# Rescheduling of next-job slot preparation and scatter-row bookkeeping in the MoE expert loop (Pool, Vector and Tensor engines)

A Trainium2 kernel in raw Bass, reviewed for correctness before it was run.

## The reference

~~~python
import jax, jax.numpy as jnp
from jax import lax
import numpy as np
D_MODEL = 1024
BATCH = 1
SEQ = 512
DEPTH = 1
HEAD_DIM = 64
A_Q_HEADS = 6
A_KV_HEADS = 2
A_GROUPS = A_Q_HEADS // A_KV_HEADS
B_Q_HEADS = 6
B_KV_HEADS = 2
B_GROUPS = B_Q_HEADS // B_KV_HEADS
M_HEADS = 4
N_MEM = 256
GRID_W = 64
Q_BLOCK = 128
WINDOW = 128
ROPE_THETA = 10000.0
N_BRANCHES = 3
N_EXPERTS = 32
TOP_K = 4
D_EXPERT = D_MODEL
SWIGLU_ALPHA = 1.702
SWIGLU_LIMIT = 7.0
MOE_BLOCK = 128
EPS = 1e-6
A_Q = A_Q_HEADS * HEAD_DIM
A_KV = A_KV_HEADS * HEAD_DIM
B_Q = B_Q_HEADS * HEAD_DIM
B_KV = B_KV_HEADS * HEAD_DIM
M_Q = M_HEADS * HEAD_DIM
GATE_W = N_BRANCHES * D_MODEL
IN_WIDTH = A_Q + 2 * A_KV + B_Q + 2 * B_KV + M_Q + GATE_W
kernel_name = "hybrid_gated_gqa_window_memory_moe_encoder"
def rmsnorm(x, g):
    xf = x.astype(jnp.float32)
    y = xf * lax.rsqrt(jnp.mean(xf * xf, axis=-1, keepdims=True) + EPS)
    return (y * g.astype(jnp.float32)).astype(x.dtype)
def rope(x, pos):
    d = x.shape[-1]
    inv = ROPE_THETA ** (-jnp.arange(0, d, 2, dtype=jnp.float32) / d)
    ang = pos.astype(jnp.float32)[:, None] * inv[None, :]
    cos, sin = jnp.cos(ang), jnp.sin(ang)
    xf = x.astype(jnp.float32)
    x1, x2 = xf[..., : d // 2], xf[..., d // 2:]
    return jnp.concatenate([x1 * cos - x2 * sin, x2 * cos + x1 * sin], axis=-1).astype(x.dtype)
def axial_rope(x, rows, cols):
    half = x.shape[-1] // 2
    return jnp.concatenate([rope(x[..., :half], rows), rope(x[..., half:], cols)], axis=-1)
def heads_q(t, kv, g):
    b, s, _ = t.shape
    return t.reshape(b, s, kv, g, HEAD_DIM).transpose(0, 2, 3, 1, 4)
def heads_kv(t, kv):
    b, s, _ = t.shape
    return t.reshape(b, s, kv, HEAD_DIM).transpose(0, 2, 1, 3)
def merge_heads(o):
    b, kv, g, s, d = o.shape
    return o.transpose(0, 3, 1, 2, 4).reshape(b, s, kv * g * d)
def global_gqa(q, k, v):
    b, kv, g, s, d = q.shape
    nb = s // Q_BLOCK
    scale = d ** -0.5
    qb = jnp.moveaxis(q.reshape(b, kv, g, nb, Q_BLOCK, d), 3, 0)
    def block(qi):
        sc = jnp.einsum('bkgqd,bksd->bkgqs', qi, k).astype(jnp.float32) * scale
        p = jax.nn.softmax(sc, axis=-1).astype(v.dtype)
        return jnp.einsum('bkgqs,bksd->bkgqd', p, v)
    o = lax.map(block, qb)
    return jnp.moveaxis(o, 0, 3).reshape(b, kv, g, s, d)
def window_gqa_sink(q, k, v, sink):
    b, kv, g, s, d = q.shape
    nb = s // Q_BLOCK
    scale = d ** -0.5
    pad = ((0, 0), (0, 0), (Q_BLOCK, Q_BLOCK), (0, 0))
    kp = jnp.pad(k, pad).reshape(b, kv, nb + 2, Q_BLOCK, d)
    vp = jnp.pad(v, pad).reshape(b, kv, nb + 2, Q_BLOCK, d)
    band = lambda t: jnp.concatenate([t[:, :, :-2], t[:, :, 1:-1], t[:, :, 2:]], axis=3)
    kw, vw = band(kp), band(vp)
    qb = q.reshape(b, kv, g, nb, Q_BLOCK, d)
    sc = jnp.einsum('bkgnqd,bknsd->bkgnqs', qb, kw).astype(jnp.float32) * scale
    blk = jnp.arange(nb)[:, None, None] * Q_BLOCK
    qpos = blk + jnp.arange(Q_BLOCK)[None, :, None]
    kpos = blk - Q_BLOCK + jnp.arange(3 * Q_BLOCK)[None, None, :]
    valid = (jnp.abs(kpos - qpos) <= WINDOW) & (kpos >= 0) & (kpos < s)
    sc = jnp.where(valid, sc, jnp.finfo(jnp.float32).min)
    sink_col = jnp.broadcast_to(sink.astype(jnp.float32).reshape(1, kv, g, 1, 1, 1), sc.shape[:-1] + (1,))
    p = jax.nn.softmax(jnp.concatenate([sc, sink_col], axis=-1), axis=-1)[..., :-1]
    o = jnp.einsum('bkgnqs,bknsd->bkgnqd', p.astype(v.dtype), vw)
    return o.reshape(b, kv, g, s, d)
def memory_attention(q, km, vm):
    scale = q.shape[-1] ** -0.5
    sc = jnp.einsum('bhsd,bhnd->bhsn', q, km).astype(jnp.float32) * scale
    p = jax.nn.softmax(sc, axis=-1).astype(vm.dtype)
    return jnp.einsum('bhsn,bhnd->bhsd', p, vm)
def moe(h, w_router, b_router, w_gu, b_gu, w_down, b_down):
    bn, s, d = h.shape
    t = bn * s
    ht = h.reshape(t, d)
    logits = (ht @ w_router + b_router).astype(jnp.float32)
    top_v, top_i = lax.top_k(logits, TOP_K)
    gate = jax.nn.softmax(top_v, axis=-1)
    a = t * TOP_K
    flat_e = top_i.reshape(a)
    flat_tok = jnp.repeat(jnp.arange(t, dtype=jnp.int32), TOP_K)
    flat_w = gate.reshape(a)
    order = jnp.argsort(flat_e)
    se = flat_e[order]
    counts = jnp.bincount(flat_e, length=N_EXPERTS)
    padded = (counts + MOE_BLOCK - 1) // MOE_BLOCK * MOE_BLOCK
    start = jnp.cumsum(counts) - counts
    pend = jnp.cumsum(padded)
    pstart = pend - padded
    dest = pstart[se] + jnp.arange(a) - start[se]
    p_rows = a + N_EXPERTS * MOE_BLOCK
    nb = p_rows // MOE_BLOCK
    row_tok = jnp.zeros((p_rows,), jnp.int32).at[dest].set(flat_tok[order])
    row_w = jnp.zeros((p_rows,), jnp.float32).at[dest].set(flat_w[order])
    blk_e = jnp.minimum(jnp.searchsorted(pend, jnp.arange(nb) * MOE_BLOCK, side='right'), N_EXPERTS - 1)
    xs = ht[row_tok].reshape(nb, MOE_BLOCK, d)
    def expert_block(args):
        xb, e = args
        gu = xb @ w_gu[e] + b_gu[e]
        g = jnp.minimum(gu[:, :D_EXPERT], SWIGLU_LIMIT)
        lin = jnp.clip(gu[:, D_EXPERT:], -SWIGLU_LIMIT, SWIGLU_LIMIT)
        act = g * jax.nn.sigmoid(SWIGLU_ALPHA * g) * (lin + 1.0)
        return act @ w_down[e] + b_down[e]
    ys = lax.map(expert_block, (xs, blk_e)).reshape(p_rows, d)
    y = jax.ops.segment_sum(ys * row_w[:, None].astype(ys.dtype), row_tok, num_segments=t)
    return y.reshape(bn, s, d)
def setup_inputs(seed: int = 0) -> dict:
    key = jax.random.key(seed)
    ks = jax.random.split(key, 24)
    f32 = jnp.float32
    w = lambda k, shape, fan_in: jax.random.normal(k, shape, f32) * fan_in ** -0.5
    gain = lambda k, shape: 1.0 + 0.02 * jax.random.normal(k, shape, f32)
    small = lambda k, shape, sc: sc * jax.random.normal(k, shape, f32)
    L = DEPTH
    return {
        "x": jax.random.normal(ks[0], (BATCH, SEQ, D_MODEL), f32),
        "mem": jax.random.normal(ks[1], (BATCH, N_MEM, D_MODEL), f32),
        "norm_mix": gain(ks[2], (L, D_MODEL)),
        "w_in": w(ks[3], (L, D_MODEL, IN_WIDTH), D_MODEL),
        "q_norm_a": gain(ks[4], (L, HEAD_DIM)),
        "k_norm_a": gain(ks[5], (L, HEAD_DIM)),
        "sink_b": small(ks[6], (L, B_Q_HEADS), 0.5),
        "norm_mem": gain(ks[7], (L, D_MODEL)),
        "w_mem_kv": w(ks[8], (L, D_MODEL, 2 * M_Q), D_MODEL),
        "w_branch_a": w(ks[9], (L, A_Q, D_MODEL), A_Q),
        "w_branch_b": w(ks[10], (L, B_Q, D_MODEL), B_Q),
        "w_branch_m": w(ks[11], (L, M_Q, D_MODEL), M_Q),
        "w_out": w(ks[12], (L, D_MODEL, D_MODEL), D_MODEL),
        "norm_ffn": gain(ks[13], (L, D_MODEL)),
        "w_router": w(ks[14], (L, D_MODEL, N_EXPERTS), D_MODEL),
        "b_router": small(ks[15], (L, N_EXPERTS), 0.01),
        "w_gate_up": w(ks[16], (L, N_EXPERTS, D_MODEL, 2 * D_EXPERT), D_MODEL),
        "b_gate_up": small(ks[17], (L, N_EXPERTS, 2 * D_EXPERT), 0.02),
        "w_down": w(ks[18], (L, N_EXPERTS, D_EXPERT, D_MODEL), D_EXPERT),
        "b_down": small(ks[19], (L, N_EXPERTS, D_MODEL), 0.02),
        "norm_final": gain(ks[20], (D_MODEL,)),
    }
def reference(x, mem, norm_mix, w_in, q_norm_a, k_norm_a, sink_b, norm_mem, w_mem_kv,
              w_branch_a, w_branch_b, w_branch_m, w_out, norm_ffn, w_router, b_router,
              w_gate_up, b_gate_up, w_down, b_down, norm_final):
    bn, s, d = x.shape
    n_rows = s // GRID_W
    pos = jnp.arange(s, dtype=jnp.int32)
    rows = jnp.repeat(jnp.arange(n_rows, dtype=jnp.int32), GRID_W, total_repeat_length=s)
    cols = pos % GRID_W
    widths = [A_Q, A_KV, A_KV, B_Q, B_KV, B_KV, M_Q]
    cuts, acc = [], 0
    for wd in widths:
        acc += wd
        cuts.append(acc)
    for l in range(DEPTH):
        h = rmsnorm(x, norm_mix[l])
        proj = h @ w_in[l]
        q_a, k_a, v_a, q_b, k_b, v_b, q_m, gates = jnp.split(proj, cuts, axis=-1)
        q_a = axial_rope(rmsnorm(heads_q(q_a, A_KV_HEADS, A_GROUPS), q_norm_a[l]), rows, cols)
        k_a = axial_rope(rmsnorm(heads_kv(k_a, A_KV_HEADS), k_norm_a[l]), rows, cols)
        y_a = merge_heads(global_gqa(q_a, k_a, heads_kv(v_a, A_KV_HEADS)))
        q_b = rope(heads_q(q_b, B_KV_HEADS, B_GROUPS), pos)
        k_b = rope(heads_kv(k_b, B_KV_HEADS), pos)
        y_b = merge_heads(window_gqa_sink(q_b, k_b, heads_kv(v_b, B_KV_HEADS), sink_b[l]))
        kv_m = rmsnorm(mem, norm_mem[l]) @ w_mem_kv[l]
        k_m, v_m = jnp.split(kv_m, 2, axis=-1)
        o_m = memory_attention(heads_kv(q_m, M_HEADS), heads_kv(k_m, M_HEADS), heads_kv(v_m, M_HEADS))
        y_m = o_m.transpose(0, 2, 1, 3).reshape(bn, s, M_Q)
        g_a, g_b, g_m = jnp.split(jax.nn.sigmoid(gates), N_BRANCHES, axis=-1)
        merged = g_a * (y_a @ w_branch_a[l]) + g_b * (y_b @ w_branch_b[l]) + g_m * (y_m @ w_branch_m[l])
        x = x + merged @ w_out[l]
        x = x + moe(rmsnorm(x, norm_ffn[l]), w_router[l], b_router[l], w_gate_up[l], b_gate_up[l],
                    w_down[l], b_down[l])
    return rmsnorm(x, norm_final)
_drawn_inputs = setup_inputs
def setup_inputs(seed=0):
    import zlib
    import numpy as np
    out = dict(_drawn_inputs(seed))
    spreads = {}
    factors = {'norm_mix': 3.018,
     'q_norm_a': 6.422,
     'k_norm_a': 7.023,
     'sink_b': 61.576,
     'norm_mem': 5.471,
     'b_gate_up': 18.361,
     'b_down': 21.312,
     'norm_final': 8.678,
     'norm_ffn': 4.428,
     'b_router': 6.634}
    for name, (base, spread) in spreads.items():
        noise = np.random.default_rng([zlib.crc32(name.encode()), seed]).standard_normal(out[name].shape)
        drawn = base * np.exp(spread * noise) if base else spread * noise
        out[name] = __import__('jax').numpy.asarray(drawn.astype(out[name].dtype))
    for name, factor in factors.items():
        out[name] = (out[name] * factor).astype(out[name].dtype)
    return out
~~~

## The kernel before

This version passed the check below.

Parts that the change does not touch are left out, as marked.

~~~python
from contextlib import ExitStack
import numpy as np
import concourse.bass as bass
from concourse import mybir
ALU = mybir.AluOpType
ACT = mybir.ActivationFunctionType
AX_X = mybir.AxisListType.X
F32 = mybir.dt.float32
F32R = mybir.dt.float32r
BF16 = mybir.dt.bfloat16
I32 = mybir.dt.int32
U32 = mybir.dt.uint32
P = 128
D = 1024
SEQ = 512
TB = SEQ // P
KD = D // P
N_MEM = 256
MB = N_MEM // P
HD = 64
N_Q = 6
GROUPS = 3
M_HEADS = 4
GRID_W = 64
EPS = 1e-6
SCALE = HD ** -0.5
MASKED = -1e30
N_EXP = 32
TOP_K = 4
ALPHA = 1.702
LIMIT = 7.0
SLOTS = 96
MAX_JOBS = (SEQ * TOP_K + N_EXP * (SLOTS - 1)) // SLOTS + 1
MOST_BLOCKS = -(-SEQ // SLOTS)
MIN_PAIRS = SEQ * TOP_K // SLOTS // 2
NJ = MAX_JOBS + MAX_JOBS % 2 + 1
QA, KA, VA = 0, 384, 512
QB, KB, VB = 640, 1024, 1152
QM, GATES = 1280, 1536
COLS = 512
UNIT = KD * COLS
W_ROPE = 4 * TB * HD
CONST_W = 3 * P + 8 + 2 * P
# ... lines 44 to 78 left out
def encoder_kernel(nc, x, mem, norm_mix, w_in, q_norm_a, k_norm_a, sink_b, norm_mem, w_mem_kv,
# ... lines 80 to 82 left out
    with ctx:
        KIB = 1024
        base = -(-nc.sbuf_base // 32) * 32
        ctx.enter_context(nc.sbuf_tensor("whole_sbuf", [P, (nc.sbuf_usable_end - base - 64) // 4], F32))
        def sb(name, shape, dt, at):
            return nc.alloc_sbuf_tensor_at(name, shape, dt, offset=base + at)
        def sem(name):
            return ctx.enter_context(nc.semaphore(name))
# ... lines 91 to 203 left out
        slot_miss = small("slot_miss", [SLOTS, 2], F32)
        slot_row = small("slot_row", [SLOTS, 2], I32)
        no_row = small("no_row", [SLOTS, 1], I32)
        sum_row = small("sum_row", [SLOTS, 2], I32)
        slot_gate = small("slot_gate", [SLOTS, 2], F32)
        job_table = small("job_table", [1, 2, 64], I32)
# ... lines 210 to 216 left out
        ps = ctx.enter_context(nc.psum_tensor("ps", [P, 8, 512], F32))
        h2_rows = nc.dram_tensor("h2_rows", (SEQ + SLOTS, D), F32).ap()
        x_rows = nc.dram_tensor("x_rows", (SEQ + SLOTS, D), F32).ap()
# ... lines 220 to 247 left out
        wl_pool = sem("wl_pool")
        gemm_ps = sem("gemm_ps")
        proj_done = sem("proj_done")
        rope_done = sem("rope_done")
# ... lines 252 to 300 left out
        slot_ready = sem("slot_ready")
        moe_chain = sem("moe_chain")
        xg_in = [sem(f"xg_in{i}") for i in range(2)]
        xt_ps = sem("xt_ps")
        xt_hi_done = sem("xt_hi_done")
        xt_lo_done = sem("xt_lo_done")
        g_ready = sem("g_ready")
        sg_ready = sem("sg_ready")
        act_clamped = sem("act_clamped")
        act_ready = sem("act_ready")
# ... lines 311 to 315 left out
        marked = sem("marked")
        rows_kept = sem("rows_kept")
        xf_in = [sem(f"xf_in{t}") for t in range(TB)]
        fgain_in = sem("fgain_in")
# ... lines 320 to 346 left out
        UNITS = 18
        BANK = [0 if u == 3 else 4 * (u % 2) for u in range(18)]
        UNIT_K = [KD] * 4 + [KD, 3, KD, 3, KD, 2] * 2 + [KD, KD]
        UNIT_TB = [TB, TB, TB, MB] + [TB] * 14
        GEMMS = [0]
# ... lines 352 to 360 left out
        def split_high(act, u):
            if u >= 2:
                act.wait_ge(gemm_ps, GEMMS[u - 1])
            for a, b in halves(u):
                act.wait_ge(*((first_in, 16) if u == a == 0 else (raw_in[u % 2], RAW_BASE[u])))
# ... lines 366 to 373 left out
        HEADS = [("a", GROUPS * g + j, g, j) for g in range(2) for j in range(GROUPS)]
        HEADS += [("m", m // 2 + GROUPS * (m % 2), m % 2, 6 + m // 2) for m in range(M_HEADS)]
        HEADS += [("b", GROUPS * g + j, g, GROUPS + j) for g in range(2) for j in range(GROUPS)]
        NH = len(HEADS)
        FIRST = {n: "amb".index(HEADS[n][0]) for n in range(NH) if n == 0 or HEADS[n][0] != HEADS[n - 1][0]}
        FIRST_B = M_HEADS + N_Q
        WIDTH = {"m": N_MEM, "a": SEQ, "b": 3 * P}
        PAIRS = (GROUPS, M_HEADS // 2, GROUPS)
        PREP_BANKS = [0, 4, 7, 11]
        PREP_LOW = [0, 4, 7, 11]
        PREP_HIGH = [0, 3, 5, 8]
# ... lines 385 to 389 left out
        PARTS, HALF = 12, UNIT // 2
        RAW_SLOTS, SPLIT_SLOTS = 8, 6
        LEAD = 4
# ... lines 393 to 405 left out
        POOL_PARTS = (1, 5, 9)
        DVE_PARTS = tuple(p for p in range(PARTS) if p not in POOL_PARTS)
        W1, G1 = 2 * UNITS, GEMMS[UNITS]
        def wait_low(eng, i, m):
            for parts, done, start in ((POOL_PARTS, wl_pool, LEAD - 2), (DVE_PARTS, wl_done, W1 - LEAD + 2)):
# ... lines 411 to 414 left out
        CHAIN, FIRST_CHAIN = 3, 1
        block = ctx.enter_context(nc.Block())
        @block.sync
        def _(sp):
# ... lines 419 to 437 left out
            for u in range(2, UNITS):
                load_unit(u)
                if u == 5:
                    sp.wait_ge(gemm_ps, GEMMS[4])
                    sp.dma_start(rope_b[:].rearrange("p a t d -> p (a t d)"), rope[:, W_ROPE // 2:]).then_inc(rope_b_in, 16)
            sp.wait_ge(y_ps, NH)
            sp.dma_start(ffn_gain[:], norm_ffn.to_broadcast([P, D])).then_inc(router_in, 16)
            sp.wait_ge(gemm_ps, GEMMS[16])
            sp.dma_start(router_w[:], w_router[0].rearrange("(k p) e -> p k e", p=P)).then_inc(router_in, 16)
            sp.dma_start(router_b[:], b_router[0].rearrange("(e a) -> e a", a=1)).then_inc(router_in, 16)
# ... lines 448 to 499 left out
        def _(act):
# ... lines 501 to 526 left out
            def take_proj(u, pieces, row=0):
                for t in range(UNIT_TB[u]):
                    if u == 0 and t == 2:
                        take_mem()
                    act.wait_ge(gemm_ps, GEMMS[u] + t + 1)
                    for dst, a, b in pieces(t):
                        src, n = ps[:, BANK[u] + t, a:b], b - a
# ... lines 534 to 582 left out
            prepare(0)
            act.wait_ge(gemm_ps, GEMMS[4])
            take_proj(3, lambda t: [(kv_mem[:, t, :], 0, COLS)], row=TB)
            exps(0)
# ... lines 587 to 606 left out
            for i in range(6):
                g = 4 + 2 * i
                for t in range(TB):
                    act.wait_ge(gemm_ps, GEMMS[g] + t + 1)
                    if i:
                        act.wait_ge(gated_done, TB * (i - 1) + t + 1)
# ... lines 613 to 618 left out
            def moe_high(i, m):
                wait_raw(act, i, m)
                if m >= SPLIT_SLOTS or not isinstance(i, int):
                    act.wait_ge(gemm_ps, i * (2 * PARTS) + (G1 + m - SPLIT_SLOTS + 1))
                nc.scalar.activation(half_of(wh, m, SPLIT_SLOTS), half_of(raw, m, RAW_SLOTS), ACT.Copy).then_inc(wh_done, 1)
            def square(t):
# ... lines 625 to 631 left out
            def take_h2(t):
# ... lines 633 to 635 left out
                nc.scalar.activation(h2_t[:, 0:4, :], ps[:, 0, :].rearrange("p (k m) -> p k m", k=4),
                                     ACT.Copy).then_inc(h2t_a, 1)
            act.wait_ge(gemm_ps, GEMMS[17])
            for m in range(2):
                moe_high(0, m)
            for t in range(TB):
                square(t)
                if t == TB - 1:
                    act.wait_ge(gemm_ps, GEMMS[UNITS])
                    moe_high(0, 2)
                if t:
# ... lines 647 to 662 left out
            with act.Fori(0, n_pairs) as i:
                for b in range(2):
# ... lines 665 to 669 left out
                    for p in range(PARTS):
# ... lines 671 to 673 left out
                        if p == 2 or p == 6:
                            act.wait_ge(g_ready, j * 2 + p // 6 + 1)
                            nc.scalar.activation(sg_sb[:], g_sb[:], ACT.Sigmoid, scale=ALPHA).then_inc(sg_ready, 1)
                        if p >= 10:
                            take_xt(j + 1, p - 10)
                    act.wait_ge(gemm_ps, j * PARTS + (G1 + PARTS))
                    act.wait_ge(added, j * 16 + 16)
                    act.wait_ge(slot_ready, j + 1)
# ... lines 682 to 684 left out
            for t in range(TB):
# ... lines 686 to 689 left out
                nc.scalar.activation(f_rt[:, t:t + 1], f_ms[:, t:t + 1], ACT.Sqrt).then_inc(frt_ready, 1)
        @block.gpsimd
        def _(pool):
            step = Tally(pool, pool_chain)
            pool.dma_start(band[:, 0:2, :], fixed[:, 3 * P + 8:5 * P + 8].rearrange("p (a n) -> p a n", a=2)).then_inc(band_in, 16)
            pool.dma_start(ident_b[:], fixed[:, 0:P]).then_inc(band_in, 16)
            nc.gpsimd.memset(ones[:], 1.0)
            nc.gpsimd.memset(band[:, 2, :], MASKED).then_inc(ones_ready, 1)
            for g in range(3):
                rows = slice(N_EXP * g, N_EXP * (g + 1))
                pool.dma_start(bias_f[rows, 0:2 * D], b_gate_up[0]).then_inc(bias_in, 16)
                pool.dma_start(bias_f[rows, 2 * D:3 * D], b_down[0]).then_inc(bias_in, 16)
            pool.wait_ge(bias_in, 96)
            def to_parts(rows):
                step.inc(nc.gpsimd.tensor_copy(bias_gu[rows, :], bias_f[rows, 0:2 * D]))
                step.link(nc.gpsimd.tensor_copy(bias_down[rows, :], bias_f[rows, 2 * D:3 * D]))
            def take_off(rows):
                step.inc(nc.gpsimd.tensor_tensor(bias_f[rows, 0:2 * D], bias_f[rows, 0:2 * D], bias_gu[rows, :], ALU.subtract))
                step.link(nc.gpsimd.tensor_tensor(bias_f[rows, 2 * D:3 * D], bias_f[rows, 2 * D:3 * D], bias_down[rows, :],
                                                  ALU.subtract))
            to_parts(slice(0, 96))
            for lo in (32, 64):
                take_off(slice(lo, lo + 32))
                to_parts(slice(lo, lo + 32))
            take_off(slice(64, 96))
            to_parts(slice(64, 96))
            nc.gpsimd.memset(q_t[:], 0.0).then_inc(q_zero, 1)
            def gather(n, s):
                nc.gpsimd.indirect_dma_start(out=xg[s][:], out_offset=None, in_=h2_rows,
                                             in_offset=bass.IndirectOffsetOnAxis(ap=slot_row[:, s:s + 1], axis=0)).then_inc(xg_in[s], 16)
            def mark(marks):
                pool.wait_ge(marked, marks + 1)
                nc.gpsimd.tensor_tensor(mark_sb[:], ones[0:1, 0:1], ones[0:1, 0:1], ALU.mult).then_inc(marked, 1)
            pool.dma_start(x_rows[SEQ:SEQ + SLOTS, :], x[0, 0:SLOTS, :]).then_inc(added, 16)
            def pool_low(i, m):
                pool.wait_ge(wh_done, i * (2 * PARTS) + (W1 + m + 1))
                nc.gpsimd.tensor_tensor(half_of(wl, m, SPLIT_SLOTS), half_of(raw, m, RAW_SLOTS),
                                        half_of(wh, m, SPLIT_SLOTS).bitcast(F32), ALU.subtract).then_inc(wl_pool, 1)
            for m in range(1, LEAD):
                pool_low(0, m)
            pool.wait_ge(rows_out, 16 * (1 + 2 * TB))
            nc.gpsimd.memset(mark_sb[:], 0.0).then_inc(marked, 1)
            nc.gpsimd.memset(no_row[:], 0)
            nc.gpsimd.memset(sum_row[:], 0).then_inc(rows_kept, 1)
            pool.wait_ge(slot_ready, 1)
            gather(0, 0)
            n_pairs = pool.value_load(job_table[0:1, 1, 0:1], min_val=MIN_PAIRS, max_val=NJ // 2)
            with pool.Fori(0, n_pairs) as i:
                for b in range(2):
                    j = i * 2 + b
                    for p in range(PARTS):
                        if p == 5:
                            pool.wait_ge(slot_ready, j + 2)
                            mark(j)
                            gather(j + 1, 1 - b)
                        if (p + LEAD) % PARTS in POOL_PARTS:
                            pool_low(i, b * PARTS + p + LEAD)
                    pool.wait_ge(y_ready, j * 2 + 2)
                    pool.wait_ge(added, j * 16 + 16)
                    nc.gpsimd.tensor_tensor(sum_row[:, b:b + 1], slot_row[:, b:b + 1], no_row[:], ALU.add).then_inc(rows_kept, 1)
                    pool.wait_ge(rows_kept, j + 2)
                    nc.gpsimd.indirect_dma_start(out=x_rows, out_offset=bass.IndirectOffsetOnAxis(ap=sum_row[:, b:b + 1], axis=0),
                                                 in_=y_sb[:], in_offset=None, compute_op=ALU.add).then_inc(added, 16)
            pool.wait_ge(added, n_pairs * 32 + 16)
            for s in range(2):
                pool.wait_ge(xg_in[s], n_pairs * 16 + 16 * (1 - s))
        @block.vector
        def _(dve):
            step = Tally(dve, dve_chain)
            dve.wait_ge(tr_ps_gain, 1)
            nc.vector.tensor_copy(gains[:], ps[:, 0, 0:2 * KD]).then_inc(gains_ready, 1)
            dve.wait_ge(gains_ready, 1)
            for k in range(KD):
                dve.wait_ge(h_hi_done, k + 1)
                nc.vector.scalar_tensor_tensor(out=h_lo[:, k, :], in0=ps[:, k, :], scalar=gains[:, k:k + 1],
                                               in1=h_hi[:, k, :].bitcast(F32), op0=ALU.mult, op1=ALU.subtract).then_inc(h_lo_done, 1)
            split_low(dve, 0)
            split_low(dve, 1)
            dve.wait_ge(sq_done, TB + MB)
            nc.vector.tensor_scalar(row_ms[:, 0:6], row_ss[:, 0:6], 1.0 / D, EPS, ALU.mult, ALU.add).then_inc(ms_ready, 1)
            dve.wait_ge(rt_ready, 1)
            nc.vector.reciprocal(row_rstd[:, 0:6], row_rt[:, 0:6]).then_inc(rstd_ready, 1)
            for q in range(KD // 2):
                dve.wait_ge(h_hi_done, KD + q + 1)
                for k in (2 * q, 2 * q + 1):
                    ins = nc.vector.scalar_tensor_tensor(out=mem_lo[:, k, :], in0=ps[:, 4 + q, (k % 2) * N_MEM:(k % 2 + 1) * N_MEM],
                                                         scalar=gains[:, KD + k:KD + k + 1], in1=mem_hi[:, k, :].bitcast(F32),
                                                         op0=ALU.mult, op1=ALU.subtract)
                ins.then_inc(h_lo_done, 1)
            split_low(dve, 2)
            dve.wait_ge(rope_in, 16 * 10)
            dve.wait_ge(proj_done, TB)
            step.link(nc.vector.tensor_tensor(squares[:], proj[:, :, 0:COLS], proj[:, :, 0:COLS], ALU.mult))
            step.link(nc.vector.tensor_reduce(head_ss[:], squares[:].rearrange("p t (h d) -> p (t h) d", d=HD), AX_X, ALU.add))
            nc.vector.tensor_scalar(head_ss[:], head_ss[:], 1.0 / HD, EPS, ALU.mult, ALU.add).then_inc(ms_ready, 1)
            dve.wait_ge(rt_ready, 2)
            step.link(nc.vector.reciprocal(head_ss[:], head_rt[:]))
            heads = [proj[:, t, 0:COLS].rearrange("p (h d) -> p h d", d=HD) for t in range(TB)]
            for t in range(TB):
                step.inc(nc.vector.tensor_tensor(heads[t], heads[t],
                                                 head_ss[:, 8 * t:8 * t + 8].rearrange("p (h a) -> p h a", a=1).to_broadcast([P, 8, HD]), ALU.mult))
            dve.wait_ge(dve_chain, step.n)
            for t in range(TB):
                step.inc(nc.vector.tensor_tensor(heads[t], heads[t], head_gain[:], ALU.mult))
            dve.wait_ge(dve_chain, step.n)
            def rotate(t, c0, table, by_cos, by_sin, groups):
                v = proj[:, t, c0:c0 + COLS]
                w = HD // groups // 2
                step.inc(nc.vector.tensor_tensor(by_cos[:].rearrange("p (h d) -> p h d", d=HD), v.rearrange("p (h d) -> p h d", d=HD),
                                                 table[:, 0, t, :].rearrange("p (h d) -> p h d", h=1).to_broadcast([P, 8, HD]), ALU.mult))
# ... lines 800 to 804 left out
                dve.wait_ge(dve_chain, step.n)
                total = nc.vector.tensor_tensor(v, by_cos[:], by_sin[:], ALU.add)
                if table is rope_b and t == TB - 1:
                    total.then_inc(rope_done, 1)
# ... lines 809 to 829 left out
            def normalise(n, half):
# ... lines 831 to 834 left out
                if kind == "b":
                    dve.wait_ge(sink_done, 2 * (n - FIRST_B) + half + 1)
                    step.link(nc.vector.tensor_tensor(total, total, sink_exp[:, n % 2, qs], ALU.add))
                step.link(nc.vector.reciprocal(row_inv[:, n % 2, qs], total))
                for qb in range(2 * half, 2 * half + 2):
# ... lines 840 to 865 left out
            for i in range(6):
# ... lines 867 to 872 left out
                for t in range(TB):
                    dve.wait_ge(gemm_ps, GEMMS[5 + 2 * i] + t + 1)
                    dve.wait_ge(gate_done, TB * i + t + 1)
                    m = merged[:, t, half * COLS:(half + 1) * COLS]
# ... lines 877 to 883 left out
                    dve.wait_ge(gated_done, TB * i + t + 1)
                    nc.vector.tensor_tensor(m, m, gated[:, t % 2, :], ALU.add).then_inc(merge_done, 1)
                if i == 5:
                    split_low(dve, 16, (1,))
# ... lines 888 to 893 left out
            def add_x(n, t):
                dve.wait_ge(gemm_ps, GEMMS[16 + n] + t + 1)
                v = x2[:, t, n * COLS:(n + 1) * COLS]
                nc.vector.tensor_tensor(v, v, ps[:, 4 * n + t, :], ALU.add).then_inc(x2_done, 1)
            def norm_h2(t):
                dve.wait_ge(sq2_done, t + 1)
                nc.vector.tensor_scalar(row_ms[:, t:t + 1], row_ss[:, t:t + 1], 1.0 / D, EPS, ALU.mult, ALU.add).then_inc(ms2_ready, 1)
                dve.wait_ge(rt2_ready, t + 1)
                step.link(nc.vector.reciprocal(row_rstd[:, t:t + 1], row_rt[:, t:t + 1]))
# ... lines 903 to 909 left out
            def add_router_bias(t):
                dve.wait_ge(lt_ps, t + 1)
                nc.vector.tensor_scalar(logits_t[:, t, :], ps[0:N_EXP, 4 + t, 0:P], router_b[:, 0:1], None, ALU.add).then_inc(lt_sb, 1)
            def take_top(t):
                dve.wait_ge(lg_ps, t + 1)
# ... lines 915 to 919 left out
            def choose(t):
                dve.wait_ge(dve_chain, step.n)
                step.link(nc.vector.tensor_copy(top_if[:, t, :], top_i[:, t, :]))
                step.link(nc.vector.tensor_tensor(one_hot[:, t, :, :], experts,
                                                  top_if[:, t:t + 1, 0:TOP_K].to_broadcast([P, N_EXP, TOP_K]), ALU.is_equal))
                step.link(nc.vector.tensor_reduce(chosen[:, t, :], one_hot[:, t, :, :], AX_X, ALU.add))
                ins = nc.vector.tensor_tensor(chosen_sum[:, t + 1, :], chosen_sum[:, t, :], chosen[:, t, :], ALU.add)
                if t == TB - 1:
                    ins.then_inc(chosen_ready, 1)
# ... lines 929 to 933 left out
            def first_slots():
# ... lines 935 to 937 left out
                nc.vector.tensor_copy(slot_rhs[:, :, 2:3], route_gate[:, :, 0:1]).then_inc(slot_hot_ready, 1)
            def take_slots(n, s, chain):
                dve.wait_ge(slot_ps, n + 1)
                nc.vector.tensor_scalar(slot_miss[:, s:s + 1], ps[0:SLOTS, 7, 1:2], cols[0:SLOTS, 5:6], cols[0:SLOTS, 4:5],
                                        ALU.mult, ALU.add).then_inc(moe_chain, 1)
                nc.vector.tensor_copy(slot_gate[:, s:s + 1], ps[0:SLOTS, 7, 2:3])
                dve.wait_ge(moe_chain, chain)
                nc.vector.tensor_tensor(slot_row[:, s:s + 1], slot_miss[:, s:s + 1], ps[0:SLOTS, 7, 0:1], ALU.add).then_inc(slot_ready, 1)
            dve.wait_ge(x2_in, 16 * TB)
            for t in range(TB):
# ... lines 948 to 973 left out
            dve.wait_ge(dve_chain, step.n)
            step.link(nc.vector.tensor_reduce(blocks[:], count_gt[:].rearrange("p m e -> p e m"), AX_X, ALU.add))
            step.link(nc.vector.tensor_scalar(blocks[:, 0:1], blocks[:, 0:1], 1.0, None, ALU.max))
            for g in range(3):
                step.inc(nc.vector.tensor_tensor_scan(blocks_end[:, g, :], ones[:, 0:N_EXP], blocks[:], 0.0, ALU.mult, ALU.add))
            dve.wait_ge(dve_chain, step.n)
            for g in range(3):
                nc.vector.tensor_tensor(blocks_start[:, g, :], blocks_end[:, g, :], blocks[:], ALU.subtract).then_inc(blocks_ready, 1)
            step.inc(nc.vector.tensor_scalar(job_table[0:1, 1, 0:1], blocks_end[0:1, 0, N_EXP - 1:N_EXP], 0.5, 0.25, ALU.mult, ALU.add))
            step.inc(nc.vector.tensor_scalar(job_table[0:1, 1, 1:2], blocks_end[0:1, 0, N_EXP - 1:N_EXP], 0.5, -0.75, ALU.mult, ALU.add))
            dve.wait_ge(blocks_ready, 3)
            step.link(nc.vector.scalar_tensor_tensor(out=place[:], in0=blocks_start[:, 0:1, :].to_broadcast([P, TB, N_EXP]), scalar=float(SLOTS),
                                                     in1=ps[:, 0, 0:P].rearrange("p (t e) -> p t e", t=TB), op0=ALU.mult, op1=ALU.add))
            step.link(nc.vector.scalar_tensor_tensor(out=place[:], in0=place[:], scalar=1.0, in1=chosen[:], op0=ALU.add, op1=ALU.mult))
            nc.vector.tensor_scalar(place[:], place[:], -1.0, None, ALU.add).then_inc(place_ready, 1)
            dve.wait_ge(place_ready, 1)
            for t in range(TB):
# ... lines 991 to 995 left out
            dve.wait_ge(dve_chain, step.n)
            step.inc(nc.vector.tensor_reduce(route_gate[:].rearrange("p t e -> p (t e)"), gate_hot[:].rearrange("p t e k -> p (t e) k"), AX_X, ALU.add))
            first_slots()
            dve.wait_ge(blocks_ps, 1)
            step.inc(nc.vector.tensor_tensor(job_ge[:], counter[0:96, 0:NJ], ps[0:96, 1, P:P + NJ], ALU.is_ge))
            step.link(nc.vector.tensor_tensor(job_lt[:], counter[0:96, 0:NJ], ps[0:96, 1, 0:NJ], ALU.is_lt))
            nc.vector.tensor_tensor(job_hot[:], job_ge[:], job_lt[:], ALU.mult).then_inc(hot_ready, 1)
            dve.wait_ge(hot_ready, 1)
            step.link(nc.vector.tensor_copy(job_hot_b[:], job_hot[:]))
            step.inc(nc.vector.tensor_copy(expert_b[:, 0, :], job_hot_b[:, 0:1].to_broadcast([96, SLOTS])))
            take_slots(0, 0, FIRST_CHAIN)
            dve.wait_ge(placet_ps, 1)
            step.inc(nc.vector.tensor_copy(place_t[:].rearrange("p t m -> p (t m)"), ps[0:N_EXP, 3, :]))
            nc.vector.tensor_copy(gate_t[:].rearrange("p t m -> p (t m)"), ps[0:N_EXP, 4, :]).then_inc(placet_ready, 1)
            dve.wait_ge(hot_ps, 1)
            step.inc(nc.vector.tensor_copy(job_table[0:1, 0, 0:NJ], ps[0:1, 2, 0:NJ]))
            dve.wait_ge(jobs_ps, 1)
            step.inc(nc.vector.scalar_tensor_tensor(out=place_job[:], in0=counter[:, 0:NJ].rearrange("p (a j) -> p a j", a=1).to_broadcast([P, TB, NJ]),
                                                    scalar=-float(SLOTS), in1=ps[:, 5, 0:TB * 64].rearrange("p (t j) -> p t j", t=TB)[:, :, 0:NJ],
                                                    op0=ALU.mult, op1=ALU.add))
            step.link(nc.vector.tensor_copy(gate_job[:], ps[:, 6, 0:TB * 64].rearrange("p (t j) -> p t j", t=TB)[:, :, 0:NJ]))
            dve.wait_ge(dve_chain, step.n)
            nc.vector.memset(table_end[:], 0.0).then_inc(table_ready, 1)
            def make_slots(n, s):
                for t in range(TB):
                    nc.vector.tensor_scalar(slot_hot[:, t, :], counter[:, 0:SLOTS], place_job[:, t, bass.ds(n, 1)], None, ALU.is_equal)
                nc.vector.tensor_copy(expert_b[:, s, :], job_hot_b[:, bass.ds(n, 1)].to_broadcast([96, SLOTS]))
                nc.vector.tensor_copy(slot_rhs[:, :, 2:3], gate_job[:, :, bass.ds(n, 1)]).then_inc(slot_hot_ready, 1)
            def low_t(dst, hi, h, done, ready, value):
                dve.wait_ge(ready, value)
                nc.vector.tensor_tensor(dst[:, 4 * h:4 * h + 4, :], ps[:, 7 - h, 0:4 * SLOTS].rearrange("p (k m) -> p k m", k=4),
                                        hi[:, 4 * h:4 * h + 4, :].bitcast(F32), ALU.subtract).then_inc(done, 1)
            dve.wait_ge(table_ready, 1)
            for h in range(2):
                low_t(xt_lo, xt_hi, h, xt_lo_done, xt_hi_done, h + 1)
            n_pairs = dve.value_load(job_table[0:1, 1, 0:1], min_val=MIN_PAIRS, max_val=NJ // 2)
            with dve.Fori(0, n_pairs) as i:
                for b in range(2):
                    j = i * 2 + b
                    for p in range(PARTS):
                        h = p // 6
                        if p == 2 or p == 6:
                            dve.wait_ge(gemm_ps, j * PARTS + (G1 + p))
                            nc.vector.tensor_scalar(g_sb[:], ps[0:SLOTS, 2 * h, :], LIMIT, None, ALU.min).then_inc(g_ready, 1)
                        if p == 4 or p == 8:
                            h = p // 8
                            dve.wait_ge(gemm_ps, j * PARTS + (G1 + p))
                            nc.vector.tensor_scalar(act_sb[:], ps[0:SLOTS, 2 * h + 1, :], LIMIT, -LIMIT, ALU.min, ALU.max).then_inc(act_clamped, 1)
                            dve.wait_ge(act_clamped, j * 2 + h + 1)
                            nc.vector.scalar_tensor_tensor(out=act_sb[:], in0=act_sb[:], scalar=1.0, in1=sg_sb[:],
                                                           op0=ALU.add, op1=ALU.mult).then_inc(act_ready, 1)
                        if p == 4:
                            dve.wait_ge(rows_kept, j + 1)
                            take_slots(j + 1, 1 - b, j * CHAIN + (FIRST_CHAIN + 2))
                        if p == 6 or p == 10:
                            h = p // 10
                            low_t(at_lo, at_hi, h, at_lo_done, at_hi_done, j * 2 + h + 1)
                        if p == 1:
                            dve.wait_ge(gemm_ps, j * PARTS + G1)
                            dve.wait_ge(slot_ps, j + 1)
                            make_slots(j + 1, 1 - b)
                        if (p + LEAD) % PARTS in DVE_PARTS:
                            moe_low(i, b * PARTS + p + LEAD)
                        if p == 3 or p == 7:
                            h = p // 7
                            dve.wait_ge(sg_ready, j * 2 + h + 1)
                            nc.vector.tensor_tensor(sg_sb[:], g_sb[:], sg_sb[:], ALU.mult).then_inc(moe_chain, 1)
                            if h == 0:
                                dve.wait_ge(moe_chain, j * CHAIN + (FIRST_CHAIN + 1))
                            else:
                                dve.wait_ge(moe_chain, j * CHAIN + (FIRST_CHAIN + 3))
                        if p >= 10:
                            low_t(xt_lo, xt_hi, p - 10, xt_lo_done, xt_hi_done, j * 2 + (3 + p - 10))
            dve.wait_ge(fgain_in, 16)
            for t in range(TB):
                dve.wait_ge(fsq_done, t + 1)
                nc.vector.tensor_scalar(f_ms[:, t:t + 1], f_ss[:, t:t + 1], 1.0 / D, EPS, ALU.mult, ALU.add).then_inc(fms_ready, 1)
                dve.wait_ge(frt_ready, t + 1)
                step.link(nc.vector.reciprocal(f_rstd[:, t:t + 1], f_rt[:, t:t + 1]))
                nc.vector.scalar_tensor_tensor(out=xf[:, t, :], in0=xf[:, t, :], scalar=f_rstd[:, t:t + 1], in1=final_gain[:],
                                               op0=ALU.mult, op1=ALU.mult).then_inc(out_ready, 1)
        @block.tensor
        def _(pe):
            def three(bank, hi, lo, w_hi, w_lo, start, stop):
                nc.tensor.matmul(bank, hi, w_hi, start=start, stop=False)
                nc.tensor.matmul(bank, hi, w_lo, start=False, stop=False)
                return nc.tensor.matmul(bank, lo, w_hi, start=False, stop=stop)
            def gemm(u, hi, lo, free, ks=None, ready=None):
                n_k = UNIT_K[u]
                ks = ks or range(n_k)
                mid = halves(u)[0][1]
                h_w, l_w = kview(wh[u % 2], n_k, COLS), kview(wl[u % 2], n_k, COLS)
                for t in range(UNIT_TB[u]):
                    free(t)
                    for k in ks:
                        if t == 0 and ready:
                            ready(k)
                        if t == 0 and k in (0, mid):
                            pe.wait_ge(wl_done, 2 * u + (2 if k else 1))
                        m = slice(t * P, (t + 1) * P)
                        last = three(ps[:, BANK[u] + t, :], hi[:, k, m], lo[:, k, m], h_w[:, k, :], l_w[:, k, :], k == 0, k == n_k - 1)
                    if ks[-1] == n_k - 1:
                        last.then_inc(gemm_ps, 1)
            def turn(bank, col, src):
                n = src.shape[0]
                return nc.tensor.transpose(ps[0:src.shape[1], bank, col:col + n], src, ident[0:n, 0:n])
            pe.wait_ge(ident_in, 16)
            pe.wait_ge(gains_in, 32)
            turn(0, 0, gain_rows[:]).then_inc(tr_ps_gain, 1)
            pe.wait_ge(gains_ready, 1)
            for t in range(TB):
                pe.wait_ge(x_in[t], 16)
                for k in range(KD):
                    last = turn(k, t * P, x_sb[:, t, k * P:(k + 1) * P])
                    if t == TB - 1:
                        last.then_inc(tr_ps, 1)
            gemm(0, h_hi, h_lo, lambda t: pe.wait_ge(h_lo_done, KD))
# ... lines 1113 to 1291 left out
                    last = turn(7 - h, k * SLOTS, xg[s][:, (4 * h + k) * P:(4 * h + k + 1) * P])
                last.then_inc(xt_ps, 1)
            def bias(bank, s, table, n):
                nc.tensor.matmul(bank, expert_b[:, s, :], table[:, n:n + COLS], start=True, stop=False)
            pe.wait_ge(slot_ready, 1)
            pe.wait_ge(table_ready, 1)
            pe.wait_ge(wl_pool, LEAD - 1)
            pe.wait_ge(xg_in[0], 16)
            turn_tokens(0, 0)
            turn_tokens(0, 1)
            n_pairs = pe.value_load(job_table[0:1, 1, 0:1], min_val=MIN_PAIRS, max_val=NJ // 2)
            with pe.Fori(0, n_pairs) as i:
                for b in range(2):
                    j = i * 2 + b
                    def turn_act(h):
                        pe.wait_ge(act_ready, j * 2 + h + 1)
                        for k in range(4):
                            last = turn(7 - h, k * SLOTS, act_sb[:, k * P:(k + 1) * P])
                        last.then_inc(at_ps, 1)
                    for p in range(PARTS):
                        c, f = p // 2, p % 2
                        h_w, l_w = half_of(wh, p + b * PARTS, SPLIT_SLOTS), half_of(wl, p + b * PARTS, SPLIT_SLOTS)
                        if c < 4:
                            if f == 0:
                                bias(ps[0:SLOTS, c, :], b, bias_gu, (c % 2) * D + (c // 2) * COLS)
                            if c == 0:
                                pe.wait_ge(xt_lo_done, j * 2 + f + 1)
                            wait_low(pe, i, b * PARTS + p)
                            for k in range(4):
                                kk, w = 4 * f + k, slice(k * COLS, (k + 1) * COLS)
                                last = three(ps[0:SLOTS, c, :], xt_hi[:, kk, :], xt_lo[:, kk, :], h_w[:, w], l_w[:, w], False, kk == KD - 1)
                            last.then_inc(gemm_ps, 1)
                        else:
                            if p == 8:
                                pe.wait_ge(at_lo_done, j * 2 + 1)
                                for n in range(2):
                                    bias(ps[0:SLOTS, 4 + n, :], b, bias_down, n * COLS)
                            if p == 10:
                                pe.wait_ge(at_lo_done, j * 2 + 2)
                            wait_low(pe, i, b * PARTS + p)
                            for k in range(2):
                                kk = 4 * (c - 4) + 2 * f + k
                                for n in range(2):
                                    w = slice(k * D + n * COLS, k * D + (n + 1) * COLS)
                                    last = three(ps[0:SLOTS, 4 + n, :], at_hi[:, kk, :], at_lo[:, kk, :], h_w[:, w], l_w[:, w], False, kk == KD - 1)
                                if p == 9 and k == 0:
                                    turn_act(1)
                            last.then_inc(gemm_ps, 1)
                        if p == 2:
                            slots(j + 1)
                        if p == 5:
                            pe.wait_ge(slot_ready, j + 2)
                            turn_act(0)
                        if p == 9:
                            pe.wait_ge(xg_in[1 - b], i * 16 + (16 if b == 0 else 32))
                            turn_tokens(1 - b, 0)
                        if p == 10:
                            turn_tokens(1 - b, 1)
_INS = ["x", "mem", "norm_mix", "w_in", "q_norm_a", "k_norm_a", "sink_b", "norm_mem", "w_mem_kv", "w_branch_a", "w_branch_b",
        "w_branch_m", "w_out", "norm_ffn", "w_router", "b_router", "w_gate_up", "b_gate_up", "w_down", "b_down", "norm_final"]
def kernel(**inputs):
    import concourse.bacc as bacc
    from concourse.bass_utils import run_bass_kernel_spmd
    nc = bacc.Bacc("TRN2", target_bir_lowering=False, num_devices=1)
    fixed, rope = constants()
    arrays, args = {}, []
    for name, a in [(n, inputs[n]) for n in _INS] + [("fixed", fixed), ("rope", rope)]:
        a = np.ascontiguousarray(a)
        arrays[f"in_{name}"] = a
        args.append(nc.dram_tensor(f"in_{name}", a.shape, mybir.dt.from_np(a.dtype), kind="ExternalInput").ap())
    out = nc.dram_tensor("out_x", (1, SEQ, D), F32, kind="ExternalOutput").ap()
    encoder_kernel(nc, *args, out)
    r = run_bass_kernel_spmd(nc, [arrays], core_ids=[0])
    return r.results[0]["out_x"]
~~~

## The change

The change prepares the next job's token slots earlier in each trip of the expert loop, so that the gather of its rows is issued sooner and is hidden behind more of the current job's matmuls. `make_slots` moves to part 0, `slots` to part 1 and `take_slots` to part 3, with the `moe_chain` counts and the `gemm_ps` wait adjusted to match. On Pool, the copy of the slot rows into `sum_row` moves to the top of the trip, off the path between `y_ready` and the accumulating scatter. A second `mark` per trip stands before that scatter.

~~~diff
--- before.py
+++ after.py
@@ -736,19 +736,20 @@
             n_pairs = pool.value_load(job_table[0:1, 1, 0:1], min_val=MIN_PAIRS, max_val=NJ // 2)
             with pool.Fori(0, n_pairs) as i:
                 for b in range(2):
                     j = i * 2 + b
+                    nc.gpsimd.tensor_tensor(sum_row[:, b:b + 1], slot_row[:, b:b + 1], no_row[:], ALU.add).then_inc(rows_kept, 1)
                     for p in range(PARTS):
-                        if p == 5:
+                        if p == 3:
                             pool.wait_ge(slot_ready, j + 2)
-                            mark(j)
+                            mark(j * 2)
                             gather(j + 1, 1 - b)
                         if (p + LEAD) % PARTS in POOL_PARTS:
                             pool_low(i, b * PARTS + p + LEAD)
                     pool.wait_ge(y_ready, j * 2 + 2)
                     pool.wait_ge(added, j * 16 + 16)
-                    nc.gpsimd.tensor_tensor(sum_row[:, b:b + 1], slot_row[:, b:b + 1], no_row[:], ALU.add).then_inc(rows_kept, 1)
                     pool.wait_ge(rows_kept, j + 2)
+                    mark(j * 2 + 1)
                     nc.gpsimd.indirect_dma_start(out=x_rows, out_offset=bass.IndirectOffsetOnAxis(ap=sum_row[:, b:b + 1], axis=0),
                                                  in_=y_sb[:], in_offset=None, compute_op=ALU.add).then_inc(added, 16)
             pool.wait_ge(added, n_pairs * 32 + 16)
             for s in range(2):
@@ -1043,16 +1044,17 @@
                             nc.vector.tensor_scalar(act_sb[:], ps[0:SLOTS, 2 * h + 1, :], LIMIT, -LIMIT, ALU.min, ALU.max).then_inc(act_clamped, 1)
                             dve.wait_ge(act_clamped, j * 2 + h + 1)
                             nc.vector.scalar_tensor_tensor(out=act_sb[:], in0=act_sb[:], scalar=1.0, in1=sg_sb[:],
                                                            op0=ALU.add, op1=ALU.mult).then_inc(act_ready, 1)
-                        if p == 4:
+                        if p == 3:
+                            dve.wait_ge(sg_ready, j * 2 + 1)
                             dve.wait_ge(rows_kept, j + 1)
-                            take_slots(j + 1, 1 - b, j * CHAIN + (FIRST_CHAIN + 2))
+                            take_slots(j + 1, 1 - b, j * CHAIN + (FIRST_CHAIN + 1))
                         if p == 6 or p == 10:
                             h = p // 10
                             low_t(at_lo, at_hi, h, at_lo_done, at_hi_done, j * 2 + h + 1)
-                        if p == 1:
-                            dve.wait_ge(gemm_ps, j * PARTS + G1)
+                        if p == 0:
+                            dve.wait_ge(gemm_ps, j * PARTS + (G1 - PARTS + 9))
                             dve.wait_ge(slot_ps, j + 1)
                             make_slots(j + 1, 1 - b)
                         if (p + LEAD) % PARTS in DVE_PARTS:
                             moe_low(i, b * PARTS + p + LEAD)
@@ -1060,9 +1062,9 @@
                             h = p // 7
                             dve.wait_ge(sg_ready, j * 2 + h + 1)
                             nc.vector.tensor_tensor(sg_sb[:], g_sb[:], sg_sb[:], ALU.mult).then_inc(moe_chain, 1)
                             if h == 0:
-                                dve.wait_ge(moe_chain, j * CHAIN + (FIRST_CHAIN + 1))
+                                dve.wait_ge(moe_chain, j * CHAIN + (FIRST_CHAIN + 2))
                             else:
                                 dve.wait_ge(moe_chain, j * CHAIN + (FIRST_CHAIN + 3))
                         if p >= 10:
                             low_t(xt_lo, xt_hi, p - 10, xt_lo_done, xt_hi_done, j * 2 + (3 + p - 10))
@@ -1336,9 +1338,9 @@
                                     last = three(ps[0:SLOTS, 4 + n, :], at_hi[:, kk, :], at_lo[:, kk, :], h_w[:, w], l_w[:, w], False, kk == KD - 1)
                                 if p == 9 and k == 0:
                                     turn_act(1)
                             last.then_inc(gemm_ps, 1)
-                        if p == 2:
+                        if p == 1:
                             slots(j + 1)
                         if p == 5:
                             pe.wait_ge(slot_ready, j + 2)
                             turn_act(0)
~~~

## The check

The check is the build for the chip, then a run in the instruction-level simulator with its race detector on. The run must end, and the outputs must be finite and agree with the reference within bounds. The ways it can end:

A. it passes
B. a data race: two accesses to the same memory (SBUF, PSUM or DRAM) that nothing orders, a PSUM bank conflict among them
C. a semaphore race: a wait that different increments can meet, or an increment or clear that is not ordered with a wait and can change what the wait sees
D. deadlock or hang: instructions wait on each other for ever, whether the build finds the cycle, the simulator stops, or the run times out
E. NaN or inf turns up in an output or on the way
F. wrong values: finite, but they differ from the reference by more than the check allows
G. a read of memory that was never written or still holds another tile's data, or an access out of bounds
H. the build refuses the kernel: no space, an operand or instruction that the hardware rules do not allow, or a check of the builder such as low-precision accumulation
I. the chip stops the program with an error

## The review, before the run

**Pool, `sum_row` and `no_row` (highest risk).** The copy `tensor_tensor(sum_row[:, b:b + 1], slot_row[:, b:b + 1], no_row[:], ALU.add)` is now the first instruction of a trip.
- `slot_row[:, b]` is safe. Trip 0 follows `pool.wait_ge(slot_ready, 1)`, and trip j follows the previous trip's wait for j+1.
- Reuse of `sum_row` against the older scatter is safe. Trip j-1 waited `added >= 16(j-1)+16`, which covers scatter j-2, the last reader of that column.
- Trip 0 against the initial memsets is not closed. `memset(no_row[:], 0)` and `memset(sum_row[:], 0).then_inc(rows_kept, 1)` are Pool writes. The copy reads `no_row` and rewrites `sum_row[:, 0:1]`.
- Between them stand only `wait_ge(slot_ready, 1)`, `gather(0, 0)`, `value_load` and the loop entry. None of these waits for `rows_kept >= 1`.
- `slot_ready` = 1 comes from DVE's `take_slots(0, 0, FIRST_CHAIN)`, and no DVE code shown waits for `rows_kept` before it.
- Previously the copy came after `pool.wait_ge(slot_ready, j + 2)`. In trip 0, DVE reached that value only after `dve.wait_ge(rows_kept, j + 1)`, which ordered the memsets through DVE. The hoist passes in front of that chain.
- Program order alone is not treated as enough elsewhere on this engine. `to_parts` and `take_off` use `step.link`, and `mark` waits for its own earlier write of `mark_sb`. The later `rows_kept, j + 2` wait protects the DMA, not this copy.
- The values would probably be right, because each partition stays on one Q7 core. A race detector that wants a semaphore between dependent same-engine accesses would report a RAW on `no_row` and a WAW on `sum_row`. From trip 1 on, `slot_ready >= 2` covers both.

**`marked`.** It starts at 1. Trip j waits 2j+1 and then 2j+2, and leaves 2j+3. The counts agree.

**`rows_kept`.** It is 1 plus one per trip. DVE's wait for j+1 means copies 0 to j-1 are done, so `slot_row[:, 1-b]` may be overwritten. Pool's wait for j+2 includes its own copy.

**`slot_gate[:, 1-b]`.** ACT uses it for y at the end of trip j-1. An early copy no longer implies `y_ready`, but the added `dve.wait_ge(sg_ready, j*2 + 1)` follows ACT's previous trip. Safe.

**`moe_chain`.** After the first 1, each trip gives slot_miss (+1), the part-3 product (+2) and the part-7 product (+3). The three waits match the new order.

**`expert_b[:, 1-b]`.** The last reader is `bias_down` at part 8 of trip j-1. The new wait is `G1 + 12(j-1) + 9`, which is the completion of part 8. At j=0 it is G1-3, and that half has no reader yet. `slot_hot` and `slot_rhs` are guarded by `slot_ps >= j+1`.

**PSUM bank 7.** PE parts 0 and 1 wait `xt_lo_done >= 2j+1` and `2j+2`, so both xt reads are over before `slots(j + 1)`. `turn_act(0)` still waits `slot_ready, j + 2`, after `take_slots` has read the bank.

**Progress.** `make_slots` in DVE part 0 needs only trip j-1 work. PE part 1 then gets its slots, DVE part 2 sees G1+12j+2, ACT gives `sg_ready`, and DVE part 3 releases Pool. No cycle appears. Pool's move from part 5 to part 3 crosses no `pool_low` call, since those fall at parts 1, 5 and 9.

**Gather.** `xg[1-b]` was last read by PE in trip j-2, and the `gemm_ps` wait in front of `slot_ready` covers that. Shapes, dtypes and arithmetic are unchanged.

The place that deserves least trust is the first-trip copy into `sum_row`, right after the unwaited memsets.

A 0.25, B 0.66, C 0.02, D 0.03, E 0.005, F 0.015, G 0.01, H 0.005, I 0.005

Forecast: B

## The result

The version failed with a data race.

~~~text
RaceCondition: Single-core race (core 0)
READ(no_row_161) without proper synchronization with prior op WRITE(no_row_161) which is Pool instruction #36, but this READ is only synchronized with Pool instructions through #32.
Prior Instruction I-1613 :  PL Memset out=[dt.int32@no_row_161_set:[[1, 96], [1, 1]]] mode=Const constant=0 
Current Instruction I-1633 :  PL TensorTensor out=[dt.int32@sum_row_162_set:[[2, 96], [1, 1]]] in=[dt.int32@slot_row_160_set:[[2, 96], [1, 1]], dt.int32@no_row_161_set:[[1, 96], [1, 1]]] op=AluOpType.add  update:S[rows_kept]++1
~~~

## The repair

A later version passed the same check. Against the failing version:

~~~diff
--- before.py
+++ after.py
@@ -712,37 +712,39 @@
                 take_off(slice(lo, lo + 32))
                 to_parts(slice(lo, lo + 32))
             take_off(slice(64, 96))
             to_parts(slice(64, 96))
             nc.gpsimd.memset(q_t[:], 0.0).then_inc(q_zero, 1)
             def gather(n, s):
                 nc.gpsimd.indirect_dma_start(out=xg[s][:], out_offset=None, in_=h2_rows,
                                              in_offset=bass.IndirectOffsetOnAxis(ap=slot_row[:, s:s + 1], axis=0)).then_inc(xg_in[s], 16)
             def mark(marks):
-                pool.wait_ge(marked, marks + 1)
+                pool.wait_ge(marked, marks + 2)
                 nc.gpsimd.tensor_tensor(mark_sb[:], ones[0:1, 0:1], ones[0:1, 0:1], ALU.mult).then_inc(marked, 1)
             pool.dma_start(x_rows[SEQ:SEQ + SLOTS, :], x[0, 0:SLOTS, :]).then_inc(added, 16)
             def pool_low(i, m):
                 pool.wait_ge(wh_done, i * (2 * PARTS) + (W1 + m + 1))
                 nc.gpsimd.tensor_tensor(half_of(wl, m, SPLIT_SLOTS), half_of(raw, m, RAW_SLOTS),
                                         half_of(wh, m, SPLIT_SLOTS).bitcast(F32), ALU.subtract).then_inc(wl_pool, 1)
             for m in range(1, LEAD):
                 pool_low(0, m)
             pool.wait_ge(rows_out, 16 * (1 + 2 * TB))
             nc.gpsimd.memset(mark_sb[:], 0.0).then_inc(marked, 1)
-            nc.gpsimd.memset(no_row[:], 0)
+            nc.gpsimd.memset(no_row[:], 0).then_inc(marked, 1)
             nc.gpsimd.memset(sum_row[:], 0).then_inc(rows_kept, 1)
             pool.wait_ge(slot_ready, 1)
             gather(0, 0)
             n_pairs = pool.value_load(job_table[0:1, 1, 0:1], min_val=MIN_PAIRS, max_val=NJ // 2)
+            pool.wait_ge(marked, 2)
             with pool.Fori(0, n_pairs) as i:
                 for b in range(2):
                     j = i * 2 + b
+                    pool.wait_ge(rows_kept, j + 1)
                     nc.gpsimd.tensor_tensor(sum_row[:, b:b + 1], slot_row[:, b:b + 1], no_row[:], ALU.add).then_inc(rows_kept, 1)
                     for p in range(PARTS):
                         if p == 3:
                             pool.wait_ge(slot_ready, j + 2)
                             mark(j * 2)
                             gather(j + 1, 1 - b)
                         if (p + LEAD) % PARTS in POOL_PARTS:
                             pool_low(i, b * PARTS + p + LEAD)
                     pool.wait_ge(y_ready, j * 2 + 2)
~~~

## Which parts matter

Each of these was run through the same check:

- only the part of the repair at lines 721 to 721 (from `pool.wait_ge(marked, marks + 1)`) of the failing version: failed with a data race, as before
- only the part of the repair at lines 732 to 732 (from `nc.gpsimd.memset(no_row[:], 0)`) of the failing version: failed with a data race, as before
- only the part of the repair at lines 737 to 737 (from `with pool.Fori(0, n_pairs) as i:`) of the failing version: deadlocked ("DeadlockException: Deadlock detected! / simulate(): machine quiescent with 32 timeline(s) still parked — deadlock: /   core 0 I-1392: parked on SemWait { wait: SyncWait { sync_type: semaphore, id: 203, ant_name: Some("at_ps"), wait_mode: sem_ge_reg, wait_value: None, wait_reg: Some("Activation_tmp_1370") }, receive_overhead_ns: 8 }")
- only the part of the repair at lines 740 to 740 (from `nc.gpsimd.tensor_tensor(sum_row[:, b:b + 1], slot_row[:, b:b + 1], no_`) of the failing version: passed the check

## Why

**The fault.** The line `nc.gpsimd.tensor_tensor(sum_row[:, b:b + 1], slot_row[:, b:b + 1], no_row[:], ALU.add).then_inc(rows_kept, 1)` moved to the top of the trip. It reads `no_row`, which Pool itself sets a little earlier with `nc.gpsimd.memset(no_row[:], 0)`. In trip 0, nothing printed in front of the copy waits for that memset.

Pool's order before the first copy is:
- the memsets of `mark_sb`, `no_row` and `sum_row`; the last one raises `rows_kept` to 1;
- `pool.wait_ge(slot_ready, 1)`, `gather(0, 0)` and the `value_load`;
- the loop entry, then the copy.

No printed wait between the memsets and the copy needs `rows_kept` at 1. `slot_ready` reaches 1 through `take_slots(0, 0, FIRST_CHAIN)`, and no printed Vector line in front of that call waits for these memsets. The tool says this in its own numbering: the write is Pool instruction #36, and the read is ordered only after Pool instructions through #32. Program order on Pool alone did not order this read after the write for this checker.

**Why the earlier version passed.** There the copy stood behind `pool.wait_ge(slot_ready, j + 2)`. In trip 0 that is `slot_ready` 2, which Vector gives in its first in-loop `take_slots`, behind `dve.wait_ge(rows_kept, j + 1)`, that is `rows_kept` 1. The memsets were therefore ordered by a round trip through Vector. The move stepped in front of that round trip. From trip 1 on, the preceding trip's `pool.wait_ge(rows_kept, j + 2)` already covers the memsets, so only trip 0 is exposed.

**What repairs it.** The runs of parts decide. `pool.wait_ge(rows_kept, j + 1)` in front of the copy passes alone. In trip 0 it waits for the `sum_row` memset, which follows the `no_row` memset on the same engine, and the checker accepts that as covering both. In later trips it asks for a value Pool has already waited for. For `sum_row` the wait is on the writer itself; for `no_row` it rests on Pool finishing the two memsets in turn, which the checker grants and no run on a chip here tests.

**What is not needed.** The other three lines give `no_row` its own increment of `marked`.
- The increment on the `no_row` memset, alone, still races: no wait in front of the copy uses it.
- `marks + 2` alone still races: `mark(0)` stands after the copy. The line only makes up for the extra increment.
- `pool.wait_ge(marked, 2)` alone deadlocks. Pool stands there before the loop with `marked` at 1. The printed increments still to come are in `mark`, inside the loop, later in Pool's own code.

In that deadlock the tool names an Activation instruction parked on `at_ps`. This fits as a consequence. Pool's in-loop `pool_low` never runs, so Tensor would stop at part 5 in `wait_low`, which stands before `turn_act(0)`, the step that raises `at_ps`. Parts of `wait_low` and of Activation's code are left out, so this chain is an inference.

**Not settled.** The message names only `no_row`; whether the second write of `sum_row[:, 0:1]` would be reported too is not shown. The three `marked` lines together, without the `rows_kept` wait, were not run. Which wait gives the bound #32 cannot be read from the printed lines.

## On a chip

Probably only the checker objects. The Trainium skill's "GPSIMD Engine Reference" gives stale reads for partitions that a different Q7 core wrote in the preceding Pool instruction, whereas here each partition's memset and copy fall to the same core. Nothing shown measures a same-core read behind such a write, so harm is not ruled out; a stale `no_row` would send the accumulating scatter to wrong rows.

## The review in hindsight

The review forecast B and named the place. The deciding step was listing what stands between the memsets and the first copy and finding that "None of these waits for `rows_kept >= 1`". It then showed that the old position had been ordered only through Vector, by `slot_ready, j + 2` behind `dve.wait_ge(rows_kept, j + 1)`.

It also named `no_row` as the read-after-write, which is the access in the message. The second race it named, the rewrite of `sum_row`, is neither confirmed nor refuted by the runs.

Its clearing of the counts and of the moved Vector and Tensor steps is borne out: adding the one wait in front of the copy, with the rest of the change left in place, passed the check.

## What to carry to other kernels

When an instruction is hoisted to the top of a loop, list every wait it used to stand behind and ask what each ordered, including orders that ran through another engine's waits. Then trace trip 0 apart from the later trips: initialisers written just before the loop may be ordered only by a wait the instruction has now passed. Program order on Pool alone did not satisfy the race detector here. The checker accepted a wait on a semaphore that a later instruction of the writing engine increments; for any such wait, check which write carries the increment. A new wait without its matching increment deadlocked.
